# A change to a kernel

A Trainium2 kernel in raw Bass. Each change is traced through the code before it is run; then its result is given, and at the end why.

## The inputs

From the reference program:

~~~python
D_MODEL = 1024
BATCH = 1
SEQ = 512
DEPTH = 2
D_MIX = D_MODEL
A_WIDTH = D_MIX // 2
B_WIDTH = D_MIX - A_WIDTH
A_HEADS = 4
A_HEAD_DIM = A_WIDTH // A_HEADS
CHUNK = 128
B_HEADS = 4
B_VAL_DIM = B_WIDTH // B_HEADS
B_KEY_DIM = B_VAL_DIM // 2
QK_WIDTH = B_HEADS * B_KEY_DIM
GATE_RANK = 16
GATE_NORMALIZER = 16.0
N_IN = 2 * A_WIDTH + 2 * QK_WIDTH + 2 * B_WIDTH + 2 * GATE_RANK
D_FF = 2816
CONV_WIDTH = 3
EPS = 1e-6
kernel_name = "hybrid_gmlp_gla_convffn_encoder"
_drawn_inputs = setup_inputs
def setup_inputs(seed: int = 0) -> dict:
    key = jax.random.key(seed)
    ks = jax.random.split(key, 20)
    f32 = jnp.float32
    nrm = lambda k, shape, scale: jax.random.normal(k, shape, f32) * scale
    return {
        "x": nrm(ks[0], (BATCH, SEQ, D_MODEL), 1.0),
        "g_mix": 1.0 + nrm(ks[1], (DEPTH, D_MODEL), 0.02),
        "w_in": nrm(ks[2], (DEPTH, D_MODEL, N_IN), D_MODEL ** -0.5),
        "w_s": nrm(ks[3], (DEPTH, A_HEADS, CHUNK, CHUNK), CHUNK ** -0.5),
        "b_s": 1.0 + nrm(ks[4], (DEPTH, A_HEADS, CHUNK), 0.1),
        "ln_g": 1.0 + nrm(ks[5], (DEPTH, A_HEADS, A_HEAD_DIM), 0.02),
        "ln_b": nrm(ks[6], (DEPTH, A_HEADS, A_HEAD_DIM), 0.02),
        "w_gate_f": nrm(ks[7], (DEPTH, GATE_RANK, QK_WIDTH), GATE_RANK ** -0.5),
        "b_gate_f": nrm(ks[8], (DEPTH, QK_WIDTH), 0.1),
        "w_gate_b": nrm(ks[9], (DEPTH, GATE_RANK, QK_WIDTH), GATE_RANK ** -0.5),
        "b_gate_b": nrm(ks[10], (DEPTH, QK_WIDTH), 0.1),
        "g_gla": 1.0 + nrm(ks[11], (DEPTH, B_HEADS, B_VAL_DIM), 0.02),
        "w_out": nrm(ks[12], (DEPTH, D_MIX, D_MODEL), D_MIX ** -0.5),
        "g_ffn": 1.0 + nrm(ks[13], (DEPTH, D_MODEL), 0.02),
        "w_up": nrm(ks[14], (DEPTH, D_MODEL, 2 * D_FF), D_MODEL ** -0.5),
        "conv_w": nrm(ks[15], (DEPTH, CONV_WIDTH, 2 * D_FF), CONV_WIDTH ** -0.5),
        "conv_b": nrm(ks[16], (DEPTH, 2 * D_FF), 0.02),
        "w_down": nrm(ks[17], (DEPTH, D_FF, D_MODEL), D_FF ** -0.5),
        "g_final": 1.0 + nrm(ks[18], (D_MODEL,), 0.02),
    }
def setup_inputs(seed=0):
    import zlib
    import numpy as np
    out = dict(_drawn_inputs(seed))
    spreads = {}
    factors = {'ln_g': 4.7,
     'ln_b': 4.745,
     'b_gate_f': 3.6,
     'b_gate_b': 3.343,
     'g_gla': 5.315,
     'g_ffn': 2.988,
     'conv_b': 3.093,
     'g_final': 2.906}
    for name, (base, spread) in spreads.items():
        noise = np.random.default_rng([zlib.crc32(name.encode()), seed]).standard_normal(out[name].shape)
        drawn = base * np.exp(spread * noise) if base else spread * noise
        out[name] = __import__('jax').numpy.asarray(drawn.astype(out[name].dtype))
    for name, factor in factors.items():
        out[name] = (out[name] * factor).astype(out[name].dtype)
    return out
~~~

## The kernel

This version passes the check below. Parts that the changes do not touch are left out, as marked.

~~~python
from contextlib import ExitStack
import concourse.bass as bass
from concourse import mybir
F32 = mybir.dt.float32
F32R = mybir.dt.float32r
U32 = mybir.dt.uint32
ALU = mybir.AluOpType
AXIS = mybir.AxisListType
ACT = mybir.ActivationFunctionType
P = 128
D, S, DEPTH = 1024, 512, 2
KT = D // P
CH = S // P
HEADS, DK = 4, 64
RANK = 16
DFF = 2816
FT = DFF // P
FULL_PARTS = 2
LAST_TILES = FT - FULL_PARTS * KT
EPS = 1e-6
RING = 4
SLAB = KT * P
N_K, N_Q, N_VB, N_VA, N_U, N_G, N_OUT = 0, 2, 4, 8, 12, 16, 20
N_FFN = N_OUT + KT
PART = 3 * KT
N_LAST = N_FFN + FULL_PARTS * PART
NS = N_LAST + 2 * LAST_TILES + KT
assert NS % RING == 0 and N_FFN % RING == 0 and N_LAST % RING == 0 and LAST_TILES % 2 == 0
HALVES = (slice(0, S // 2), slice(S // 2, S))
H = S // 2
KP = KT // 2
QUADS = KT // RING
# ... lines 33 to 45 left out
def encoder(nc, xT, slabs, rank_w, gate_w, gate_b, spatial_w, spatial_b, ln_gb, gains, gla_gain, conv, consts, outT):
    with ExitStack() as ctx:
        def sb(name, shape, dt=F32):
            return ctx.enter_context(nc.sbuf_tensor(name, shape, dt))
        def sem(name):
            return ctx.enter_context(nc.semaphore(name))
# ... lines 52 to 54 left out
        feat_hi = sb("feat_hi", [P, 4 * S], F32R)
        feat_lo = sb("feat_lo", [P, 4 * S], F32R)
        with nc.sbuf_tensor("u", [P, 4 * S], F32) as u:
            pass
        feat2_hi = sb("feat2_hi", [P, 4 * S], F32R)
        with nc.sbuf_tensor("va", [P, 4 * S], F32) as va:
            pass
        feat2_lo = sb("feat2_lo", [P, 4 * S], F32R)
        w_raw = sb("w_raw", [P, RING * SLAB])
        w_hi = sb("w_hi", [P, RING * SLAB], F32R)
# ... lines 65 to 68 left out
        t_hi = sb("t_hi", [P, KP * 3 * H], F32R)
        t_lo = sb("t_lo", [P, KP * 3 * H], F32R)
        sb("arena_last", [P, 3 * S])
        sum_s2 = sb("sum_s2", [P, SLAB])
# ... lines 73 to 76 left out
        RW = KT * 2 * RANK
# ... lines 78 to 86 stand in the diff
        consts_sb = sb("consts_sb", [P, 2 * P])
# ... lines 88 to 101 left out
        ident, after = (consts_sb[:, i * P:(i + 1) * P] for i in range(2))
        def slot(i, n=1):
            return arena[:, i * S:(i + n) * S]
# ... lines 105 to 114 left out
        sq = [slot(12 + i) for i in range(8)]
        vb = [slot(16 + t) for t in range(4)]
# ... lines 117 to 123 stand in the diff
        y = [bank[:, :] for bank in side_banks]
        silu_of = [y[0], y[2]]
        gated = [y[1], y[3]]
# ... lines 127 to 140 left out
        def rank_of(L):
            raw = rank_raw[:, bass.ds(L * RW, RW)].rearrange("p (k r) -> p k r", k=KT)
# ... lines 143 to 146 left out
        raw_part = [[sem(f"raw_part{j}_{part}") for part in range(2)] for j in range(2)]
        hi_part = [sem(f"hi_part{j}") for j in range(2)]
        lo_part = [sem(f"lo_part{j}") for j in range(2)]
        gains_loaded, par_loaded = sem("gains_loaded"), sem("par_loaded")
        rank_loaded, vec_loaded = sem("rank_loaded"), sem("vec_loaded")
        raw_loaded = [sem(f"raw_loaded{i}") for i in range(RING)]
        hi_done, lo_done = sem("hi_done"), sem("lo_done")
        group_used = sem("group_used")
        acc_ready = sem("acc_ready")
        side_ready = sem("side_ready")
# ... lines 157 to 187 left out
        feat_hi_done, feat_ready = sem("feat_hi_done"), sem("feat_ready")
        x_done = sem("x_done")
        y_ready, centre_done, taps_done = sem("y_ready"), sem("centre_done"), sem("taps_done")
        silu_done, gated_done = sem("silu_done"), sem("gated_done")
# ... lines 192 to 198 stand in the diff
        waits_passed = sem("waits_passed")
        NF = KT + FT
        NX = 4 * KT
        NY = 2 * FT
        def on_its_own(eng):
# ... lines 204 to 211 stand in the diff
            eng.dma_start(x[:, first * S:(first + n) * S].rearrange("p (k s) -> p k s", k=n),
# ... lines 213 to 215 left out
        def _(sp):
            def load_slab(L, q, j):
                sp.wait_ge(lo_done, L * NS + q * RING + (j + 1))
                sp.dma_start(w_raw[:, j * SLAB:(j + 1) * SLAB],
                             slabs[bass.ds(L * NS + q * RING + j, 1), :, :].rearrange("o p n -> (o p) n")
                             ).then_inc(raw_loaded[j], 16)
# ... lines 222 to 238 left out
            with sp.Fori(0, DEPTH) as L:
# ... lines 240 to 242 left out
                with sp.If(L < 1):
# ... lines 244 to 246 left out
                    sp.dma_start(gate_b_sb[:, :], gate_b).then_inc(vec_loaded, 16)
                for dst, src in (
                        (gate_sb[:, :], gate_w[bass.ds(L, 1), :, :].rearrange("o p n -> (o p) n")),
                        (spatial_sb[:, :], spatial_w[bass.ds(L, 1), :, :].rearrange("o p n -> (o p) n")),
# ... lines 251 to 259 stand in the diff
                sp.dma_start(outT[first * P:(first + n) * P, w].rearrange("(k p) s -> p k s", p=P),
                             slot(12 + first, n).rearrange("p (k s) -> p k s", k=n)[:, :, w]
# ... lines 262 to 267 left out
        def _(pool):
# ... lines 269 to 284 left out
            def low_slabs(L, first, end):
                with pool.Fori(L * (NS // RING) + first // RING, L * (NS // RING) + end // RING) as q:
                    for j in range(RING):
                        pool.wait_ge(hi_done, q * RING + (j + 1))
                        low(j, raw(j)).then_inc(lo_done, 1)
# ... lines 290 to 318 stand in the diff
        def _(act):
            def split_hi(j):
                w = slice(j * SLAB, (j + 1) * SLAB)
                act.activation(w_hi[:, w], w_raw[:, w], ACT.Copy).then_inc(hi_done, 1)
# ... lines 323 to 325 left out
            def gain_hi(m, r):
                act.activation(xg_hi[:, bass.ds(m * S, S)], x[:, bass.ds(m * S, S)], ACT.Copy,
                               scale=gains_sb[:, bass.ds(r * KT + m, 1)]).then_inc(xg_hi_done, 1)
# ... lines 329 to 390 left out
            with act.Fori(0, DEPTH) as L:
# ... lines 392 to 528 left out
                def up_quad(slab, tile, feat):
                    for b in range(2):
                        f = L * FT + tile + b
                        for v in range(2):
# ... lines 533 to 536 left out
                            act.activation(z[j], y[j], ACT.Identity,
                                           scale=conv_sb[:, bass.ds(coef + 1, 1)],
                                           bias=conv_sb[:, bass.ds(coef + 3, 1)]).then_inc(centre_done, 1)
                            act.wait_ge(raw_loaded[j], 16 * (L * (NS // RING)) + 4 * slab + 32)
                            split_hi(j)
                            if v == 0:
                                act.wait_ge(taps_done, f * 4 + 2)
                                act.activation(silu_of[b], z[j], ACT.Silu).then_inc(silu_done, 1)
# ... lines 545 to 617 stand in the diff
                    with act.If(L * NS + (slab + m + RING) < DEPTH * NS):
                        act.wait_ge(raw_loaded[j], 16 * (L * (NS // RING)) + 4 * slab + 16 * (m // RING) + 32)
# ... lines 620 to 639 stand in the diff
                act.activation(ln_std[:, 0:1], ones[:, 0:1], ACT.Sqrt)
# ... lines 641 to 665 left out
        def _(dve):
# ... lines 667 to 706 left out
            with dve.Fori(0, DEPTH) as L:
# ... lines 708 to 883 left out
                def up_quad(slab, tile, feat, feat_lo_of):
# ... lines 885 to 888 left out
                    for b in range(2):
                        f = L * FT + tile + b
                        for v in range(2):
# ... lines 892 to 900 left out
                            for tap, to, of in ((0, z[j][:, 1:S], y[j][:, 0:S - 1]),
                                                (2, z[j][:, 0:S - 1], y[j][:, 1:S])):
                                dve.scalar_tensor_tensor(out=to, in0=of,
                                                         scalar=conv_sb[:, bass.ds(coef + tap, 1)], in1=to,
                                                         op0=ALU.mult, op1=ALU.add).then_inc(taps_done, 1)
                                dve.wait_ge(taps_done, f * 4 + (2 * v + tap // 2 + 1))
# ... lines 907 to 914 stand in the diff
                    def taps(b, v):
                        j = 2 * b + v
                        coef = ((f + b) * 2 + v) * 4
                        dve.wait_ge(centre_done, (f + b) * 2 + v + 1)
                        dve.wait_ge(y_ready, (f + b) * 2 + v + 1)
                        for tap, to, of in ((0, z[j][:, 1:S], y[j][:, 0:S - 1]),
                                            (2, z[j][:, 0:S - 1], y[j][:, 1:S])):
                            dve.scalar_tensor_tensor(out=to, in0=of,
                                                     scalar=conv_sb[:, bass.ds(coef + tap, 1)], in1=to,
                                                     op0=ALU.mult, op1=ALU.add).then_inc(taps_done, 1)
                            dve.wait_ge(taps_done, (f + b) * 4 + (2 * v + tap // 2 + 1))
# ... lines 926 to 945 stand in the diff
                    dve.tensor_tensor(t1, gated[0][:, H:S], even_copy, ALU.subtract).then_inc(t_done, 1)
                    taps(1, 0)
# ... lines 948 to 1032 stand in the diff
                def last_down(m):
                    add_to_x(L * NS + (m + N_LAST + 2 * LAST_TILES), m, m % RING)
# ... lines 1035 to 1090 left out
        def _(pe):
# ... lines 1092 to 1132 left out
            for L in range(DEPTH):
# ... lines 1134 to 1314 left out
                with pe.Fori(0, KT // RING) as q:
                    for j in (1, 2, 3):
# ... lines 1317 to 1319 left out
                        if j == 1:
                            project_pair(feat, KT, (feat_ready, L * NF))
                        else:
                            project(j, feat)
# ... lines 1324 to 1330 stand in the diff
                            pe.wait_ge(ssq_added, (L * 2 + 2) * KT)
# ... lines 1332 to 1346 left out
                def unit(bank, slot_of, pairs, moving, first):
                    for k in pairs:
                        for r in range(2):
                            a = slot_of * SLAB + r * (SLAB // 2) + k * P
                            xh, xl = moving(k)
                            out = acc[bank][:, r * H:(r + 1) * H]
                            pe.matmul(out, w_hi[:, a:a + P], xh, start=(first and k == 0 and r == 0), stop=False,
                                      skip_group_check=True)
                            pe.matmul(out, w_hi[:, a:a + P], xl, start=False, stop=False, skip_group_check=True)
                            last = pe.matmul(out, w_lo[:, a:a + P], xh, start=False, stop=(k == KP - 1),
                                             skip_group_check=True)
                    return last
# ... lines 1359 to 1368 left out
                b11, t1, b21, b22 = part_of(0, 0), part_of(0, 1), part_of(1, 0), part_of(1, 1)
# ... lines 1370 to 1426 stand in the diff
                    tiles = KT if part < FULL_PARTS else LAST_TILES
                    slab = N_FFN + part * PART
# ... lines 1429 to 1499 left out
    slabs = []
# ... lines 1501 to 1507 left out
        for first in range(0, FT, KT):
# ... lines 1509 to 1517 left out
    slabs = np.stack(slabs)
# ... lines 1519 to 1547 left out
~~~

## The check

Each version is built for the chip and then run in the instruction-level simulator with its race detector on. The run must end, and the outputs must be finite and agree with the reference within bounds. A version can fail by a data race, a semaphore race, a deadlock, NaN or inf, wrong values, a read of memory that it has not written, or a refusal by the build. The simulator fills memory that was never written with NaN and refuses most reads of bytes that still belong to an earlier tile.

## Change 1, to the kernel above

~~~diff
--- before.py
+++ after.py
@@ -78,9 +78,9 @@
         rank_split = sb("rank_split", [P, KT * P], F32R)
         gate_sb = sb("gate_sb", [P, 4 * P])
         gate_b_sb = sb("gate_b_sb", [P, DEPTH * 4])
-        spatial_sb = sb("spatial_sb", [P, HEADS * P])
-        spatial_b_sb = sb("spatial_b_sb", [P, HEADS * P])
-        ln_sb = sb("ln_sb", [P, 2 * HEADS * P])
+        mixer_sb = sb("mixer_sb", [P, 4 * HEADS * P])
+        spatial_sb, spatial_b_sb = mixer_sb[:, 0:HEADS * P], mixer_sb[:, HEADS * P:2 * HEADS * P]
+        ln_sb = mixer_sb[:, 2 * HEADS * P:4 * HEADS * P]
         gains_sb = sb("gains_sb", [P, (2 * DEPTH + 1) * KT])
         gla_sb = sb("gla_sb", [P, DEPTH * HEADS])
         conv_sb = sb("conv_sb", [P, DEPTH * FT * 8])
@@ -117,7 +117,8 @@
         mt = vb
         state = arena[:, 20 * S:23 * S].rearrange("p (s d r e) -> p s d r e", s=3, d=2, r=2)
         z = [slot(i) for i in range(4)]
-        sum_s1, sum_s4 = slot(4, 2), slot(6, 2)
+        sum_s4, sum_s1 = mixer_sb[:, 0:SLAB], mixer_sb[:, SLAB:2 * SLAB]
+        second_raw = {1: slot(4, 2), 3: slot(6, 2)}
         t_raw, even_copy = slot(20, 2), slot(22)[:, 0:H]
         acc = [ctx.enter_context(nc.psum_tensor(f"acc{i}", [P, S], F32)) for i in range(RING)]
         side_banks = [ctx.enter_context(nc.psum_tensor(f"side{i}", [P, S], F32)) for i in range(RING)]
@@ -192,7 +193,8 @@
         final_done, out_stored = sem("final_done"), sem("out_stored")
         half_ready, x_half_done = sem("half_ready"), sem("x_half_done")
         sq_half_done, ssq_half_done = sem("sq_half_done"), sem("ssq_half_done")
-        hi_sum, lo_sum, sum_done = sem("hi_sum"), sem("lo_sum"), sem("sum_done")
+        hi_sum, lo_sum = sem("hi_sum"), sem("lo_sum")
+        sum_done, sum_done_pool = sem("sum_done"), sem("sum_done_pool")
         unit_done, unit_added = sem("unit_done"), sem("unit_added")
         even_copied, t2_done, t_done = sem("even_copied"), sem("t2_done"), sem("t_done")
         t_hi_done, t_ready = sem("t_hi_done"), sem("t_ready")
@@ -204,8 +206,10 @@
             eng.sem_inc(waits_passed, 1)
         def raw(j):
             return w_raw[:, j * SLAB:(j + 1) * SLAB]
-        def quad_at(L, part, g):
-            return L * (FULL_PARTS * QUADS) + part * QUADS + g, part * PART + (N_FFN + 2 * KT + g * RING)
+        def raw_of(g, j):
+            return second_raw[j] if g and j in second_raw else raw(j)
+        def quads_at(L, part):
+            return L * FULL_PARTS + part, part * PART + (N_FFN + 2 * KT)
         def load_x(eng, g):
             first, n = X_GROUPS[g][0], len(X_GROUPS[g])
             rows = xT[first * P:(first + n) * P, :].rearrange("(k p) s -> p k s", p=P)
@@ -251,9 +255,25 @@
                         (spatial_b_sb[:, :], spatial_b[bass.ds(L, 1), :].broadcast_to([P, HEADS * P])),
                         (ln_sb[:, :], ln_gb[bass.ds(L, 1), :].broadcast_to([P, 2 * HEADS * P]))):
                     sp.dma_start(dst, src).then_inc(par_loaded, 16)
-                with sp.Fori(1, NS // RING) as q:
-                    for j in range(RING):
-                        load_slab(L, q, j)
+                def load_groups(first, end):
+                    with sp.Fori(first, end) as q:
+                        for j in range(RING):
+                            load_slab(L, q, j)
+                def load_second_quad(part):
+                    _, slab = quads_at(L, part)
+                    n = L * NS + slab + RING
+                    for j in (1, 3, 0, 2):
+                        if j not in second_raw:
+                            sp.wait_ge(lo_done, n + j + 1)
+                        sp.dma_start(raw_of(1, j), slabs[bass.ds(n + j, 1), :, :].rearrange("o p n -> (o p) n")
+                                     ).then_inc(raw_loaded[j], 16)
+                before = 1
+                for part in range(FULL_PARTS):
+                    second = (quads_at(0, part)[1] + RING) // RING
+                    load_groups(before, second)
+                    load_second_quad(part)
+                    before = second + 1
+                load_groups(before, NS // RING)
             def store(half, first, n):
                 w = HALVES[half]
                 sp.wait_ge(final_done, half * KT + first + n)
@@ -290,29 +310,51 @@
             def low(slot_of, source):
                 w = slice(slot_of * SLAB, (slot_of + 1) * SLAB)
                 return pool.tensor_tensor(w_lo[:, w], source, w_hi[:, w].bitcast(F32), ALU.subtract)
-            def low_quad(L, part, g):
-                n, slab = quad_at(L, part, g)
-                pool.wait_ge(hi_sum, 3 * n + 1)
+            def low_quads(L, part):
+                m, slab = quads_at(L, part)
+                n = L * NS + slab
+                pool.wait_ge(hi_sum, 6 * m + 1)
                 low(0, raw(0)).then_inc(lo_sum, 1)
-                pool.wait_ge(hi_sum, 3 * n + 2)
+                pool.wait_ge(raw_loaded[1], 16 * (n // RING) + 16)
+                pool.wait_ge(raw_loaded[3], 16 * (n // RING) + 16)
+                if m:
+                    pool.wait_ge(sum_done, 6 * m)
+                pool.tensor_tensor(sum_s1, raw(1), raw(3), ALU.add).then_inc(sum_done_pool, 1)
+                pool.wait_ge(sum_done_pool, 2 * m + 1)
+                pool.tensor_tensor(sum_s2[:, :], sum_s1, raw(0), ALU.subtract).then_inc(sum_done_pool, 1)
+                pool.wait_ge(hi_sum, 6 * m + 2)
                 low(1, sum_s1).then_inc(lo_sum, 1)
-                pool.wait_ge(hi_done, L * NS + slab + 1)
-                pool.wait_ge(sum_done, 4 * n + 4)
+                pool.wait_ge(hi_done, n + 1)
+                pool.wait_ge(sum_done, 6 * m + 2)
                 low(2, sum_s2[:, :]).then_inc(lo_done, 1)
-                pool.wait_ge(hi_sum, 3 * n + 3)
+                pool.wait_ge(hi_sum, 6 * m + 3)
                 low(3, raw(2)).then_inc(lo_sum, 1)
-                pool.wait_ge(hi_done, L * NS + slab + 2)
+                pool.wait_ge(hi_done, n + 2)
                 low(0, raw(1)).then_inc(lo_done, 1)
-                pool.wait_ge(hi_done, L * NS + slab + 3)
+                pool.wait_ge(hi_done, n + 3)
                 low(1, sum_s4).then_inc(lo_done, 1)
-                pool.wait_ge(hi_done, L * NS + slab + 4)
+                pool.wait_ge(hi_done, n + 4)
                 low(2, raw(3)).then_inc(lo_done, 1)
+                pool.wait_ge(hi_sum, 6 * m + 4)
+                low(3, raw(0)).then_inc(lo_sum, 1)
+                pool.wait_ge(hi_sum, 6 * m + 5)
+                low(1, sum_s1).then_inc(lo_sum, 1)
+                pool.wait_ge(hi_sum, 6 * m + 6)
+                low(0, raw(2)).then_inc(lo_sum, 1)
+                pool.wait_ge(hi_done, n + 5)
+                pool.wait_ge(sum_done, 6 * m + 6)
+                low(2, sum_s2[:, :]).then_inc(lo_done, 1)
+                pool.wait_ge(hi_done, n + 6)
+                low(3, second_raw[1]).then_inc(lo_done, 1)
+                pool.wait_ge(hi_done, n + 7)
+                low(1, sum_s4).then_inc(lo_done, 1)
+                pool.wait_ge(hi_done, n + 8)
+                low(2, second_raw[3]).then_inc(lo_done, 1)
             for L in range(DEPTH):
                 before = RING if L == 0 else 0
                 for part in range(FULL_PARTS):
                     low_slabs(L, before, N_FFN + part * PART + 2 * KT)
-                    for g in range(QUADS):
-                        low_quad(L, part, g)
+                    low_quads(L, part)
                     before = N_FFN + (part + 1) * PART
                 low_slabs(L, before, NS)
         @block.scalar
@@ -545,73 +587,106 @@
                         act.wait_ge(gated_done, f + 1)
                         on_its_own(act)
                         act.activation(feat(b), gated[b], ACT.Copy).then_inc(feat_hi_done, 1)
-                def up_pair(slab, tile, stage, even, odd, t_of, split):
+                def raw_at(j, slab):
+                    act.wait_ge(raw_loaded[j], 16 * (L * (NS // RING)) + 4 * slab + 16)
+                def unit_hi(slot_of, source, done):
+                    act.activation(w_hi[:, slot_of * SLAB:(slot_of + 1) * SLAB], source, ACT.Copy).then_inc(done, 1)
+                def up_pair(slab, tile, stage, even, odd, t_of, down=None):
                     f = L * FT + tile
-                    for b in range(2):
-                        for v in range(2):
-                            j = 2 * b + v
-                            coef = ((f + b) * 2 + v) * 4
-                            act.wait_ge(y_ready, (f + b) * 2 + v + 1)
-                            on_its_own(act)
-                            act.activation(z[j], y[j], ACT.Identity,
-                                           scale=conv_sb[:, bass.ds(coef + 1, 1)],
-                                           bias=conv_sb[:, bass.ds(coef + 3, 1)]).then_inc(centre_done, 1)
-                            split(j)
-                            if j == 2:
-                                act.wait_ge(t_done, stage * 2 + 1)
-                                on_its_own(act)
-                                act.activation(even(H), t_raw[:, 0:H], ACT.Copy).then_inc(t_hi_done, 1)
-                            if v == 0:
-                                act.wait_ge(taps_done, (f + b) * 4 + 2)
-                                act.activation(silu_of[b], z[j], ACT.Silu).then_inc(silu_done, 1)
-                        if b == 0:
-                            act.wait_ge(gated_done, f + 1)
-                            act.activation(even_copy, gated[0][:, 0:H], ACT.Copy).then_inc(even_copied, 1)
-                            act.activation(even(0), gated[0][:, 0:H], ACT.Copy).then_inc(feat_hi_done, 1)
+                    def centre(b, v):
+                        j = 2 * b + v
+                        coef = ((f + b) * 2 + v) * 4
+                        act.wait_ge(y_ready, (f + b) * 2 + v + 1)
+                        on_its_own(act)
+                        act.activation(z[j], y[j], ACT.Identity,
+                                       scale=conv_sb[:, bass.ds(coef + 1, 1)],
+                                       bias=conv_sb[:, bass.ds(coef + 3, 1)]).then_inc(centre_done, 1)
+                    def silu(b):
+                        act.wait_ge(taps_done, (f + b) * 4 + 2)
+                        act.activation(silu_of[b], z[2 * b], ACT.Silu).then_inc(silu_done, 1)
+                    def next_hi(j):
+                        raw_at(j, slab + RING)
+                        split_hi(j)
+                    if down is not None:
+                        m, first = down
+                    centre(0, 0)
+                    if down is None:
+                        next_hi(0)
+                    else:
+                        raw_at(0, first)
+                        unit_hi(0, raw(0), hi_sum)
+                    silu(0)
+                    centre(0, 1)
+                    if down is None:
+                        next_hi(1)
+                    else:
+                        act.wait_ge(sum_done_pool, 2 * m + 1)
+                        unit_hi(1, sum_s1, hi_sum)
+                    act.wait_ge(gated_done, f + 1)
+                    act.activation(even_copy, gated[0][:, 0:H], ACT.Copy).then_inc(even_copied, 1)
+                    act.activation(even(0), gated[0][:, 0:H], ACT.Copy).then_inc(feat_hi_done, 1)
+                    centre(1, 0)
+                    act.wait_ge(t_done, stage * 2 + 1)
+                    on_its_own(act)
+                    act.activation(even(H), t_raw[:, 0:H], ACT.Copy).then_inc(t_hi_done, 1)
+                    if down is None:
+                        next_hi(2)
+                    else:
+                        act.wait_ge(sum_done_pool, 2 * m + 2)
+                        unit_hi(2, sum_s2[:, :], hi_done)
+                    silu(1)
+                    if down is None:
+                        centre(1, 1)
+                        next_hi(3)
+                    else:
+                        act.wait_ge(acc_ready, L * NS + slab + RING)
+                        raw_at(2, first)
+                        unit_hi(3, raw(2), hi_sum)
+                        centre(1, 1)
+                        act.wait_ge(unit_done, 14 * m + 1)
+                        act.wait_ge(sum_done, 6 * m + 2)
+                        unit_hi(0, raw(1), hi_done)
                     act.wait_ge(t_done, stage * 2 + 2)
                     on_its_own(act)
                     act.activation(odd, gated[1], ACT.Copy).then_inc(feat_hi_done, 1)
                     act.activation(t_of, t_raw[:, H:4 * H], ACT.Copy).then_inc(t_hi_done, 1)
-                def raw_at(j, slab):
-                    act.wait_ge(raw_loaded[j], 16 * (L * (NS // RING)) + 4 * slab + 16)
-                def unit_hi(slot_of, source, done):
-                    act.activation(w_hi[:, slot_of * SLAB:(slot_of + 1) * SLAB], source, ACT.Copy).then_inc(done, 1)
-                def first_units(n, slab, j):
-                    if j == 0:
-                        raw_at(0, slab)
-                        unit_hi(0, raw(0), hi_sum)
-                    elif j == 1:
-                        act.wait_ge(sum_done, 4 * n + 1)
-                        unit_hi(1, sum_s1, hi_sum)
-                    elif j == 2:
-                        act.wait_ge(sum_done, 4 * n + 2)
-                        unit_hi(2, sum_s2[:, :], hi_done)
-                    else:
-                        raw_at(2, slab)
-                        unit_hi(3, raw(2), hi_sum)
-                def last_units(n, slab):
-                    act.wait_ge(unit_done, 7 * n + 1)
-                    act.wait_ge(sum_done, 4 * n + 4)
-                    unit_hi(0, raw(1), hi_done)
-                    act.wait_ge(unit_done, 7 * n + 2)
+                def down_quads(part):
+                    m, slab = quads_at(L, part)
+                    act.wait_ge(unit_done, 14 * m + 2)
                     unit_hi(1, sum_s4, hi_done)
-                    act.wait_ge(unit_done, 7 * n + 3)
+                    act.wait_ge(unit_done, 14 * m + 3)
                     unit_hi(2, raw(3), hi_done)
-                def down_quads(part):
-                    n, slab = quad_at(L, part, 0)
-                    last_units(n, slab)
-                    act.wait_ge(unit_done, 7 * n + 5)
-                    first_units(n + 1, slab + RING, 0)
-                    first_units(n + 1, slab + RING, 1)
-                    act.wait_ge(unit_done, 7 * n + 6)
-                    first_units(n + 1, slab + RING, 3)
-                    act.wait_ge(unit_done, 7 * n + 7)
-                    first_units(n + 1, slab + RING, 2)
-                    last_units(n + 1, slab + RING)
-                    for j in range(RING):
-                        act.wait_ge(unit_done, 7 * n + (12, 13, 14, 14)[j])
-                        raw_at(j, slab + 2 * RING)
-                        split_hi(j)
+                    act.wait_ge(unit_done, 14 * m + 4)
+                    raw_at(0, slab + RING)
+                    unit_hi(3, raw(0), hi_sum)
+                    act.wait_ge(unit_done, 14 * m + 5)
+                    act.wait_ge(sum_done, 6 * m + 3)
+                    unit_hi(1, sum_s1, hi_sum)
+                    act.wait_ge(unit_done, 14 * m + 6)
+                    raw_at(2, slab + RING)
+                    unit_hi(0, raw(2), hi_sum)
+                    act.wait_ge(unit_done, 14 * m + 7)
+                    act.wait_ge(sum_done, 6 * m + 5)
+                    unit_hi(2, sum_s2[:, :], hi_done)
+                    act.wait_ge(unit_done, 14 * m + 8)
+                    unit_hi(3, second_raw[1], hi_done)
+                    act.wait_ge(unit_done, 14 * m + 9)
+                    act.wait_ge(sum_done, 6 * m + 6)
+                    unit_hi(1, sum_s4, hi_done)
+                    act.wait_ge(unit_done, 14 * m + 10)
+                    raw_at(3, slab + RING)
+                    unit_hi(2, second_raw[3], hi_done)
+                    act.wait_ge(unit_done, 14 * m + 11)
+                    raw_at(0, slab + 2 * RING)
+                    split_hi(0)
+                    act.wait_ge(unit_done, 14 * m + 13)
+                    raw_at(1, slab + 2 * RING)
+                    split_hi(1)
+                    act.wait_ge(unit_done, 14 * m + 14)
+                    raw_at(2, slab + 2 * RING)
+                    split_hi(2)
+                    raw_at(3, slab + 2 * RING)
+                    split_hi(3)
                 def last_down(slab, m, next_first):
                     j = m % RING
                     act.wait_ge(acc_ready, L * NS + slab + (m + 1))
@@ -620,20 +695,16 @@
                         split_hi(j)
                     emit(m, j, L * 2 + 2, (x_done, L * NX + (m + NX - KT + 1 + RING)), not next_first)
                 with act.Fori(0, FULL_PARTS) as part:
-                    def stage_of(half, dst, q, split):
-                        up_pair(part * PART + q * RING + (N_FFN + half * 8), part * KT + q * 2 + half * 4,
-                                L * (FULL_PARTS * KP) + part * KP + q + half * 2,
-                                lambda at: dst[:, bass.ds(q * (2 * S) + at, H)], dst[:, bass.ds(q * (2 * S) + S, S)],
-                                t_hi[:, bass.ds((q + half * 2) * (3 * H), 3 * H)], split)
-                    def next_slab(half, q):
-                        def split(j):
-                            raw_at(j, part * PART + q * RING + (N_FFN + half * 8 + RING))
-                            split_hi(j)
-                        return split
-                    with act.Fori(0, 2) as q:
-                        stage_of(0, feat_hi, q, next_slab(0, q))
-                    stage_of(1, feat2_hi, 0, next_slab(1, 0))
-                    stage_of(1, feat2_hi, 1, lambda j: first_units(*quad_at(L, part, 0), j))
+                    def stage_of(k, down=None):
+                        hi, at = (feat_hi, feat2_hi)[k // 2], (k % 2) * 2 * S
+                        up_pair(part * PART + (N_FFN + k * RING), part * KT + 2 * k,
+                                L * (FULL_PARTS * KP) + part * KP + k,
+                                lambda a: hi[:, at + a:at + a + H], hi[:, at + S:at + 2 * S],
+                                t_hi[:, k * 3 * H:(k + 1) * 3 * H], down)
+                    stage_of(0)
+                    stage_of(1)
+                    stage_of(2)
+                    stage_of(3, quads_at(L, part))
                     down_quads(part)
                 for q in range(LAST_TILES // 2):
                     up_quad(N_LAST + q * RING, FULL_PARTS * KT + 2 * q, lambda b: featT(True, 2 * q + b))
@@ -907,8 +978,26 @@
                         dve.wait_ge(silu_done, f + 1)
                         dve.tensor_tensor(gated[b], silu_of[b], z[2 * b + 1], ALU.mult).then_inc(gated_done, 1)
                     low_part(1)
-                def up_pair(slab, tile, stage, hi, lo, t_at, sums, added):
-                    f = L * FT + tile
+                def pair_parts(k):
+                    hi, lo = (feat_hi, feat2_hi)[k // 2], (feat_lo, feat2_lo)[k // 2]
+                    at = (k % 2) * 2 * S
+                    return (lambda a, n: hi[:, at + a:at + a + n]), (lambda a, n: lo[:, at + a:at + a + n])
+                def odd_low(part, k):
+                    hi, lo = pair_parts(k)
+                    t_at = slice(k * 3 * H, (k + 1) * 3 * H)
+                    stage = L * (FULL_PARTS * KP) + part * KP + k
+                    dve.wait_ge(feat_hi_done, L * NF + part * KT + (KT + 2 * k + 2))
+                    dve.tensor_tensor(lo(S, S), gated[1], hi(S, S).bitcast(F32), ALU.subtract).then_inc(feat_ready, 1)
+                    dve.wait_ge(t_hi_done, stage * 2 + 2)
+                    dve.tensor_tensor(t_lo[:, t_at], t_raw[:, H:4 * H], t_hi[:, t_at].bitcast(F32),
+                                      ALU.subtract).then_inc(t_ready, 1)
+                def up_pair(part, k):
+                    f = L * FT + part * KT + 2 * k
+                    slab = part * PART + (N_FFN + k * RING)
+                    stage = L * (FULL_PARTS * KP) + part * KP + k
+                    hi, lo = pair_parts(k)
+                    t1, t2, t3, t4 = (t_raw[:, i * H:(i + 1) * H] for i in range(4))
+                    m, first = quads_at(L, part)
                     def scale(j):
                         dve.wait_ge(acc_ready, L * NS + slab + (j + 1))
                         dve.tensor_tensor(y[j], acc[j][:, :], rstdT[:, :], ALU.mult).then_inc(y_ready, 1)
@@ -926,20 +1015,19 @@
                     def gate(b):
                         dve.wait_ge(silu_done, f + b + 1)
                         dve.tensor_tensor(gated[b], silu_of[b], z[2 * b + 1], ALU.mult).then_inc(gated_done, 1)
-                    t1, t2, t3, t4 = (t_raw[:, i * H:(i + 1) * H] for i in range(4))
                     scale(0)
+                    if k:
+                        odd_low(part, k - 1)
                     taps(0, 0)
-                    if sums is not None:
-                        sums(1)
-                        sums(2)
                     scale(1)
                     taps(0, 1)
                     gate(0)
-                    if sums is not None:
-                        sums(4)
-                        sums(3)
+                    if k == KP - 1:
+                        dve.wait_ge(sum_done_pool, 2 * m + 2)
+                        dve.wait_ge(raw_loaded[2], 16 * (L * (NS // RING)) + 4 * first + 16)
+                        dve.tensor_tensor(sum_s4, raw(2), sum_s2[:, :], ALU.subtract).then_inc(sum_done, 1)
                     scale(2)
-                    dve.wait_ge(feat_hi_done, L * NF + tile + (KT + 1))
+                    dve.wait_ge(feat_hi_done, L * NF + part * KT + (KT + 2 * k + 1))
                     dve.tensor_tensor(lo(0, H), gated[0][:, 0:H], hi(0, H).bitcast(F32),
                                       ALU.subtract).then_inc(feat_ready, 1)
                     dve.wait_ge(even_copied, stage + 1)
@@ -948,85 +1036,64 @@
                     dve.wait_ge(t_hi_done, stage * 2 + 1)
                     dve.tensor_tensor(lo(H, H), t1, hi(H, H).bitcast(F32), ALU.subtract).then_inc(t_ready, 1)
                     scale(3)
+                    if k == KP - 1:
+                        dve.tensor_tensor(raw(1), raw(0), raw(1), ALU.subtract).then_inc(sum_done, 1)
                     taps(1, 1)
                     gate(1)
                     dve.wait_ge(gated_done, f + 2)
                     dve.tensor_tensor(t2, gated[1][:, H:S], t1, ALU.subtract).then_inc(t2_done, 1)
                     dve.wait_ge(t2_done, stage + 1)
-                    dve.tensor_tensor(t3, t2, gated[0][:, 0:H], ALU.subtract)
-                    dve.tensor_tensor(t4, gated[1][:, 0:H], t2, ALU.subtract).then_inc(t_done, 1)
-                    if added is not None:
-                        added()
-                    dve.wait_ge(feat_hi_done, L * NF + tile + (KT + 2))
-                    dve.tensor_tensor(lo(S, S), gated[1], hi(S, S).bitcast(F32), ALU.subtract).then_inc(feat_ready, 1)
-                    dve.wait_ge(t_hi_done, stage * 2 + 2)
-                    dve.tensor_tensor(t_lo[:, t_at], t_raw[:, H:4 * H], t_hi[:, t_at].bitcast(F32),
-                                      ALU.subtract).then_inc(t_ready, 1)
-                def sums_of(part, g):
-                    n, slab = quad_at(L, part, g)
-                    def loaded(j):
-                        dve.wait_ge(raw_loaded[j], 16 * (L * (NS // RING)) + 4 * slab + 16)
-                    def make(which):
-                        if which == 1:
-                            loaded(1)
-                            loaded(3)
-                            if g:
-                                dve.wait_ge(lo_sum, 3 * n - 1)
-                            dve.tensor_tensor(sum_s1, raw(1), raw(3), ALU.add).then_inc(sum_done, 1)
-                        elif which == 2:
-                            loaded(0)
-                            dve.wait_ge(sum_done, 4 * n + 1)
-                            if g:
-                                dve.wait_ge(lo_done, L * NS + slab + 1)
-                            dve.tensor_tensor(sum_s2[:, :], sum_s1, raw(0), ALU.subtract).then_inc(sum_done, 1)
-                        elif which == 4:
-                            loaded(2)
-                            dve.wait_ge(sum_done, 4 * n + 2)
-                            if g:
-                                dve.wait_ge(lo_done, L * NS + slab + 3)
-                            dve.tensor_tensor(sum_s4, raw(2), sum_s2[:, :], ALU.subtract).then_inc(sum_done, 1)
-                        else:
-                            dve.tensor_tensor(raw(1), raw(0), raw(1), ALU.subtract).then_inc(sum_done, 1)
-                    return make
+                    dve.tensor_tensor(t4, gated[1][:, 0:H], t2, ALU.subtract)
+                    dve.tensor_tensor(t3, t2, gated[0][:, 0:H], ALU.subtract).then_inc(t_done, 1)
                 def add_unit(g, i, half, bank, n_units, done, before=None):
                     if before is not None:
                         dve.wait_ge(unit_added, before)
                     dve.wait_ge(unit_done, n_units)
-                    to = x[:, g * RING * S:(g + 1) * RING * S].rearrange("p (r i s) -> p r i s", r=2, i=2)
-                    to = to[:, :, i, half * H:(half + 1) * H]
-                    dve.tensor_tensor(to, to, acc[bank][:, :].rearrange("p (r s) -> p r s", r=2),
-                                      ALU.add).then_inc(done, 1)
+                    to = x[:, g * RING * S:(g + 1) * RING * S].rearrange("p (r i t s) -> p r i t s", r=2, i=2, t=2)
+                    of = acc[bank][:, :].rearrange("p (r s) -> p r s", r=2)
+                    if half is None:
+                        to, of = to[:, :, i, :, :], of.unsqueeze(2).broadcast_to([P, 2, 2, H])
+                    else:
+                        to = to[:, :, i, half, :]
+                    dve.tensor_tensor(to, to, of, ALU.add).then_inc(done, 1)
+                def down_quads(part):
+                    m, slab = quads_at(L, part)
+                    n = L * NS + slab
+                    units, added = 14 * m, 6 * m
+                    loads = 16 * (L * (NS // RING)) + 4 * slab + 32
+                    add_unit(0, 0, 0, 0, units + 1, unit_added)
+                    odd_low(part, KP - 1)
+                    add_unit(0, 1, 1, 1, units + 2, unit_added)
+                    dve.wait_ge(raw_loaded[1], loads)
+                    dve.wait_ge(raw_loaded[3], loads)
+                    dve.wait_ge(lo_sum, 6 * m + 2)
+                    dve.tensor_tensor(sum_s1, second_raw[1], second_raw[3], ALU.add).then_inc(sum_done, 1)
+                    add_unit(0, 0, 1, 0, units + 3, unit_added)
+                    dve.wait_ge(raw_loaded[0], loads)
+                    dve.tensor_tensor(second_raw[1], raw(0), second_raw[1], ALU.subtract).then_inc(sum_done, 1)
+                    add_unit(0, 0, 0, 2, units + 4, x_done, added + 1)
+                    dve.wait_ge(sum_done, 6 * m + 3)
+                    dve.wait_ge(lo_done, n + 1 + RING)
+                    dve.tensor_tensor(sum_s2[:, :], sum_s1, raw(0), ALU.subtract).then_inc(sum_done, 1)
+                    add_unit(0, 0, 1, 1, units + 5, x_done, added + 3)
+                    dve.wait_ge(raw_loaded[2], loads)
+                    dve.wait_ge(sum_done, 6 * m + 5)
+                    dve.wait_ge(lo_done, n + 3 + RING)
+                    dve.tensor_tensor(sum_s4, raw(2), sum_s2[:, :], ALU.subtract).then_inc(sum_done, 1)
+                    add_unit(0, 1, None, 0, units + 6, x_done, added + 2)
+                    dve.wait_ge(x_done, L * NX + part * KT + (KT + RING + 3))
+                    add_unit(0, 1, 0, 2, units + 7, x_done)
+                    add_unit(1, 0, 0, 3, units + 8, unit_added)
+                    add_unit(1, 1, 1, 1, units + 9, unit_added)
+                    add_unit(1, 0, 1, 3, units + 10, unit_added)
+                    add_unit(1, 0, 0, 2, units + 11, x_done, added + 4)
+                    add_unit(1, 1, 1, 3, units + 12, x_done, added + 5)
+                    add_unit(1, 0, 1, 1, units + 13, x_done, added + 6)
+                    add_unit(1, 1, 0, 3, units + 14, x_done)
                 with dve.Fori(0, FULL_PARTS) as part:
-                    def stage_of(half, hi, lo, q, sums=None, added=None):
-                        up_pair(part * PART + q * RING + (N_FFN + half * 8), part * KT + q * 2 + half * 4,
-                                L * (FULL_PARTS * KP) + part * KP + q + half * 2,
-                                lambda at, n: hi[:, bass.ds(q * (2 * S) + at, n)],
-                                lambda at, n: lo[:, bass.ds(q * (2 * S) + at, n)],
-                                bass.ds((q + half * 2) * (3 * H), 3 * H), sums, added)
-                    n, _ = quad_at(L, part, 0)
-                    with dve.Fori(0, 2) as q:
-                        stage_of(0, feat_hi, feat_lo, q)
-                    stage_of(1, feat2_hi, feat2_lo, 0)
-                    stage_of(1, feat2_hi, feat2_lo, 1, sums_of(part, 0),
-                             lambda: add_unit(0, 0, 0, 0, 7 * n + 1, unit_added))
-                    add_unit(0, 1, 1, 1, 7 * n + 2, unit_added)
-                    add_unit(0, 0, 1, 0, 7 * n + 3, unit_added)
-                    add_unit(0, 0, 1, 1, 7 * n + 4, x_done, 3 * n + 3)
-                    add_unit(0, 1, 1, 0, 7 * n + 5, x_done, 3 * n + 2)
-                    make = sums_of(part, 1)
-                    make(1)
-                    add_unit(0, 0, 0, 2, 7 * n + 6, x_done, 3 * n + 1)
-                    make(2)
-                    make(4)
-                    make(3)
-                    add_unit(0, 1, 0, 0, 7 * n + 7, x_done)
-                    add_unit(1, 0, 0, 3, 7 * n + 8, unit_added)
-                    add_unit(1, 1, 1, 2, 7 * n + 9, unit_added)
-                    add_unit(1, 0, 1, 3, 7 * n + 10, unit_added)
-                    add_unit(1, 0, 0, 1, 7 * n + 11, x_done, 3 * n + 4)
-                    add_unit(1, 1, 1, 3, 7 * n + 12, x_done, 3 * n + 5)
-                    add_unit(1, 0, 1, 2, 7 * n + 13, x_done, 3 * n + 6)
-                    add_unit(1, 1, 0, 3, 7 * n + 14, x_done)
+                    for k in range(KP):
+                        up_pair(part, k)
+                    down_quads(part)
                 for q in range(LAST_TILES // 2):
                     up_quad(N_LAST + q * RING, FULL_PARTS * KT + 2 * q, lambda b: featT(True, 2 * q + b),
                             lambda b: featT(False, 2 * q + b))
@@ -1324,7 +1391,7 @@
                 def up_first(slab, x_before, with_scale):
                     for j in range(RING):
                         slab_wait(slab + j)
-                        pe.wait_ge(x_done, L * NX + (x_before + RING + j + 1 + RING))
+                        pe.wait_ge(x_done, L * NX + (x_before + RING + (j + 1 if with_scale or j != 1 else 3) + RING))
                         project(j, xg, ready=(xg_ready, L * 16 + KT) if with_scale and j == 0 else None)
                         if with_scale and j == 0:
                             pe.wait_ge(o_gated, L * 4 + 2)
@@ -1370,57 +1437,58 @@
                 t2, t3, t4 = t_part(2), t_part(3), t_part(4)
                 every_pair = range(KP)
                 def down_quads(part):
-                    n, slab = quad_at(L, part, 0)
+                    m, slab = quads_at(L, part)
+                    n = L * NS + slab + RING
                     feats = L * NF + KT + part * KT
-                    stages = 2 * KP * (L * FULL_PARTS + part)
+                    stages = 2 * KP * m
                     ys = L * NY + part * 2 * KT + 2 * KT - RING
                     xs = L * NX + RING + KT + part * KT
-                    pe.wait_ge(lo_sum, 3 * n + 1)
+                    pe.wait_ge(lo_sum, 6 * m + 1)
                     pe.wait_ge(y_ready, ys + 1)
                     pe.wait_ge(feat_ready, feats + KT - 1)
                     unit(0, 0, every_pair, b11, True).then_inc(unit_done, 1)
-                    pe.wait_ge(lo_sum, 3 * n + 2)
+                    pe.wait_ge(lo_sum, 6 * m + 2)
                     pe.wait_ge(y_ready, ys + 2)
                     pe.wait_ge(t_ready, stages + 2 * KP - 1)
                     unit(1, 1, every_pair, t1, True).then_inc(unit_done, 1)
-                    pe.wait_ge(lo_sum, 3 * n + 3)
+                    pe.wait_ge(lo_sum, 6 * m + 3)
                     pe.wait_ge(y_ready, ys + 3)
                     unit(2, 3, range(0, 2), b21, True)
-                    pe.wait_ge(lo_done, L * NS + slab + 1 + RING)
-                    pe.wait_ge(unit_added, 3 * n + 1)
+                    pe.wait_ge(lo_done, n + 1)
+                    pe.wait_ge(unit_added, 6 * m + 1)
                     unit(0, 2, range(0, 3), t2, False)
                     pe.wait_ge(t_ready, stages + 2 * KP)
                     unit(0, 2, range(3, 4), t2, False).then_inc(unit_done, 1)
-                    pe.wait_ge(lo_done, L * NS + slab + 3 + RING)
-                    pe.wait_ge(unit_added, 3 * n + 2)
                     pe.wait_ge(feat_ready, feats + KT)
+                    unit(2, 3, range(2, 4), b21, False).then_inc(unit_done, 1)
+                    pe.wait_ge(lo_done, n + 3)
+                    pe.wait_ge(unit_added, 6 * m + 2)
                     unit(1, 1, every_pair, b22, False).then_inc(unit_done, 1)
-                    pe.wait_ge(unit_added, 3 * n + 3)
+                    pe.wait_ge(unit_added, 6 * m + 3)
                     unit(0, 0, every_pair, t3, False).then_inc(unit_done, 1)
-                    unit(2, 3, range(2, 4), b21, False).then_inc(unit_done, 1)
-                    pe.wait_ge(lo_done, L * NS + slab + 4 + RING)
+                    pe.wait_ge(lo_done, n + 4)
+                    pe.wait_ge(x_done, xs + 1)
+                    unit(2, 2, every_pair, t4, True).then_inc(unit_done, 1)
+                    pe.sem_inc(acc_ready, RING)
+                    pe.wait_ge(lo_sum, 6 * m + 4)
+                    pe.wait_ge(y_ready, ys + 4)
+                    unit(3, 3, every_pair, b11, True).then_inc(unit_done, 1)
+                    pe.wait_ge(lo_sum, 6 * m + 5)
                     pe.wait_ge(x_done, xs + 2)
-                    unit(0, 2, every_pair, t4, False).then_inc(unit_done, 1)
-                    pe.sem_inc(acc_ready, RING)
-                    n, slab, xs = n + 1, slab + RING, xs + RING
-                    pe.wait_ge(lo_sum, 3 * n + 1)
-                    pe.wait_ge(y_ready, ys + 4)
-                    unit(3, 0, every_pair, b11, True).then_inc(unit_done, 1)
-                    pe.wait_ge(lo_sum, 3 * n + 2)
-                    pe.wait_ge(x_done, xs - RING + 3)
-                    unit(2, 1, every_pair, t1, True).then_inc(unit_done, 1)
-                    pe.wait_ge(lo_done, L * NS + slab + 1 + RING)
-                    pe.wait_ge(unit_added, 3 * n + 1)
+                    unit(1, 1, every_pair, t1, True).then_inc(unit_done, 1)
+                    pe.wait_ge(lo_done, n + 5)
+                    pe.wait_ge(unit_added, 6 * m + 4)
                     unit(3, 2, every_pair, t2, False).then_inc(unit_done, 1)
-                    pe.wait_ge(lo_sum, 3 * n + 3)
-                    unit(1, 3, every_pair, b21, True).then_inc(unit_done, 1)
-                    pe.wait_ge(lo_done, L * NS + slab + 2 + RING)
-                    pe.wait_ge(unit_added, 3 * n + 3)
-                    unit(3, 0, every_pair, t3, False).then_inc(unit_done, 1)
-                    pe.wait_ge(lo_done, L * NS + slab + 3 + RING)
-                    unit(2, 1, every_pair, b22, False).then_inc(unit_done, 1)
-                    pe.wait_ge(lo_done, L * NS + slab + 4 + RING)
-                    pe.wait_ge(x_done, xs + 2)
+                    pe.wait_ge(lo_sum, 6 * m + 6)
+                    pe.wait_ge(x_done, xs + 4)
+                    unit(2, 0, every_pair, b21, True).then_inc(unit_done, 1)
+                    pe.wait_ge(lo_done, n + 6)
+                    pe.wait_ge(unit_added, 6 * m + 6)
+                    unit(3, 3, every_pair, t3, False).then_inc(unit_done, 1)
+                    pe.wait_ge(lo_done, n + 7)
+                    unit(1, 1, every_pair, b22, False).then_inc(unit_done, 1)
+                    pe.wait_ge(lo_done, n + 8)
+                    pe.wait_ge(x_done, xs + 6)
                     unit(3, 2, every_pair, t4, False).then_inc(unit_done, 1)
                     pe.sem_inc(acc_ready, RING)
                 for part in range(FULL_PARTS + 1):
~~~

### Trace

1. Hunks in order.
- `mixer_sb` (2048 columns) replaces three tiles as views.
- `sum_s4`, `sum_s1` move onto `mixer_sb`; arena slots 4–7 become `second_raw`.
- Semaphore `sum_done_pool` is added.
- `raw_of` is added; `quads_at` replaces `quad_at`.
- SP: `load_groups` and `load_second_quad`.
- Pool: `low_quads` makes `sum_s1` and `sum_s2` of the first quad.
- ACT: `up_pair`, `down_quads` and the stage loop are unrolled and reordered.
- DVE: `odd_low` is deferred one stage; `add_unit` can broadcast a PSUM bank; new order of sums and adds.
- PE: a changed wait in `up_first`, new order and banks in `down_quads`.

2. Space. The three old tiles total 512 + 512 + 1024 columns, the same 2048 as `mixer_sb`. There is no growth.

3. `mixer_sb` aliasing. `sum_s4` covers the two spatial views and `sum_s1` covers `ln_sb`. Could the next layer's `par_loaded` DMAs hit them while live? SP first issues all of layer L's loads, the last waiting on `lo_done` for slabs after the second down quads, which Pool increments after its reads of both sums. ACT's reads precede those lows through `hi_sum`/`hi_done`. In the other direction Pool writes `sum_s1` only after `pool.wait_ge(hi_sum, 6 * m + 1)`, which ACT gives after a stage-3 `y_ready`, past the mixer. The mixer's own lines are left out.

4. SP arithmetic. `N_FFN` = 28, `PART` = 24, `N_LAST` = 76, `NS` = 96. Part 0: slab 44, second 12; groups 1..11, then group 12 by `load_second_quad`. Part 1: slab 68, second 18; groups 13..17, then 18, then 19..23. Every group is loaded once.

5. Refills of `raw(0)` and `raw(2)`. With n = L*96 + 48, `sp.wait_ge(lo_done, n + j + 1)` asks for the first and third `lo_done` of `low_quads`. Before the first, Pool waits `sum_done, 6 * m + 2`, so DVE's `raw(2)` and `raw(0)` reads are over. The third follows `low(3, raw(2))`, itself after ACT's `hi_sum` 3. These two refills are ordered.

6. Loads into `second_raw`. For j = 1 and 3 the branch `if j not in second_raw` skips the wait. Are arena slots 4–7 free? The last preceding wait is `load_slab(L, 11, 3)`: `lo_done` ≥ L*96 + 48, the low of slab 43. For part 1 that comes after part 0's `low(2, second_raw[3])` in Pool order. The data is free as far as the printed lines show; earlier arena users are left out.

7. The same two DMAs also increment `raw_loaded[1]` and `raw_loaded[3]`. Does anything make the previous DMA on those semaphores complete first? Layer 0, part 0, j = 1:
- `load_slab(L, 11, 1)` waits `lo_done` ≥ 46, the low of slab 41, and issues slab 45 into `raw(1)` with +16 on `raw_loaded[1]`.
- `load_slab(L, 11, 2)` and `(11, 3)` wait `lo_done` ≥ 47 and ≥ 48, the lows of slabs 42 and 43. Neither depends on slab 45 having landed.
- `load_second_quad(0)` then issues slab 49 into `second_raw[1]` with +16 on `raw_loaded[1]`, without a wait.
The first consumer of slab 45 is Pool: `pool.wait_ge(raw_loaded[1], 16 * (n // RING) + 16)` with n = 44, so 192. Eleven earlier loads make 176; slab 45 makes 192; slab 49 makes 208. With both in flight, engine completions of slab 49 can supply part of the 16 between 176 and 192. The Trainium skill's DMA page states that two in-flight DMAs sharing one semaphore allow exactly this, and that completion is not FIFO per issuing engine. Pool's `tensor_tensor(sum_s1, raw(1), raw(3), ...)` could then read `raw(1)` before it landed.

8. Does another line close it? SP waits on no `raw_loaded` value in the printed load paths. In `load_slab` generally, slab n waits for the low of slab n − 4, which implies that slab's load; that chain is what is missing here. For j = 3 it is tighter: slab 47 is issued, then slab 49, then slab 51 on `raw_loaded[3]`, with no wait after slab 47. Pool's wait of 192 on `raw_loaded[3]` can be met by either. The suspicion stands.

9. Later waits on these semaphores. DVE's `loads` = 208 needs both DMAs in full, so it is sound. The next `raw_loaded[1]` load, slab 53, waits `lo_done` ≥ 54, after the consumers. Only the 192-type wait of each part is ambiguous: j = 1 and j = 3, in two parts and two layers.

10. Deadlock in stage 3. ACT waits `unit_done, 14 * m + 1` before copying the odd half. PE's first unit needs `feats + KT - 1` = 7 features: stage 2's odd one comes from `odd_low(part, 2)` inside DVE's stage 3, and stage 3's even one precedes `scale(3)`. It also needs `lo_sum` 6m+1 and `y_ready` ys+1, both earlier. ACT's `sum_done` 6m+2 comes before DVE's `taps(1, 1)`. No cycle appears.

11. Slots of `w_hi` in the second quad: 3 after unit 4, 1 after 5, 0 after 6, 2 after 7, 3 after 8, 1 after 9, 2 after 10. PE uses slots 3,1,2,0,3,1,2 for units 8..14, and the refills at 11, 13, 14 follow the last use of each slot. The reuse is consistent.

12. PSUM banks. Unit 7 starts bank 2 after `x_done` xs+1, the read of unit 4. Unit 9 starts bank 1 after xs+2; unit 11 starts bank 2 after xs+4. In `up_first` j = 1 waits for the seventh add, which reads bank 1. Banks are read out before reuse.

13. Operands. The broadcast add has one PSUM input, and its view [P, 2, 2, 256] matches `to`. Pool's new sums touch SBUF only. DVE rewrites `sum_s1` after `lo_sum` 6m+2, `sum_s2` after the fifth `lo_done` condition, and `sum_s4` after the third; each covers the readers. `t4` precedes `t3`, which carries `t_done`.

14. Weighing. The one fault found is the pair of overlapping DMAs on `raw_loaded[1]` and on `raw_loaded[3]`, where Pool's wait for the first quad can be met by the second quad's increments. It is met first in layer 0, part 0. The values would likely come out right on an ordinary schedule, since the earlier load is old by then; the ordering is nevertheless absent. The forecast is a semaphore race. The remaining doubt is whether the detector treats loads of one queue as ordered.

Verdict before the run: it fails with a semaphore race (chance of passing: 27 in 100).

### Result

The version failed with a semaphore race.

~~~text
SemaphoreRace: Pool (I-396) waits for semaphore $119 raw_loaded1 >= 192, which can be met by SP (I-159) (incremented it to 192) and also by SP (I-186) (incremented it to 208): on hardware the wait may pass after either.
~~~

## Trying a fix

Steps 7 and 8 found this fault. I-396 is Pool's wait of 192 on `raw_loaded[1]`; I-159 is slab 45's load, and I-186 is slab 49's from `load_second_quad`. SP must see the first quad's count before issuing the second, for both j = 1 and j = 3.

~~~diff
--- before.py
+++ after.py
@@ -264,5 +264,7 @@
                     n = L * NS + slab + RING
                     for j in (1, 3, 0, 2):
-                        if j not in second_raw:
+                        if j in second_raw:
+                            sp.wait_ge(raw_loaded[j], 16 * (L * (NS // RING)) + 4 * slab + 16)
+                        else:
                             sp.wait_ge(lo_done, n + j + 1)
                         sp.dma_start(raw_of(1, j), slabs[bass.ds(n + j, 1), :, :].rearrange("o p n -> (o p) n")
~~~

With slab 44 the new wait is 192, and with slab 68 it is 288, each plus 384 per layer: the same counts as Pool's. The second increment is then ordered after the increments that Pool's wait counted. SP waits only for DMAs already issued, so no cycle arises, and no space is added. What remains is a hidden second fault, likeliest among the left-out users of arena slots 4 to 7 or of the mixer tiles. Chance of passing: 82 in 100.

The patched version passed the check.

The run confirms that the two SP waits remove the race for both semaphores and that no second fault was hidden, within the check; the patched version was not run on a chip. It cures the fault. What it gives up is having slabs 45 and 49, or 47 and 51, in flight together. The cause's "must" is too strong: separate semaphores would also keep the counts apart. The forecast's remaining risk was a guess about left-out lines.

## Why change 1 failed

The rule comes from the Trainium skill's DMA page: completion is not FIFO, and the engine increments of a later DMA can fill the count that a wait expects of an earlier one. Where a wait counts a DMA's increment, an uncounted increment is safe only when it is ordered after the wait or after the increments that the wait counted.

Before the change, `load_slab` made slab 49 wait for `lo_done` ≥ 50, given after slab 45 had been used. A chip is exposed as well: Pool could add a `raw(1)` that has only partly landed.

The trace in hindsight. Step 7 decided it, with the right cause, and step 8 rightly names the missing chain.

Step 13 is false at "`sum_s2` after the fifth `lo_done` condition". DVE waits `lo_done` ≥ n + 1 + RING = 49, the first increment of `low_quads`. That one follows `low(2, sum_s2[:, :])`, so the ordering conclusion holds.

Steps 3 and 6 rest on left-out mixer and arena lines. Step 4's group 0 and step 12's `x_before` also come from lines not shown.

The result settles step 14's doubt for this wait: the detector does not treat the increments of these two SP loads on `raw_loaded[1]` as ordered. The ambiguity on `raw_loaded[3]` is of the same form, and the patched version closes it by the same wait.

To carry over. When a change sends a DMA to a new buffer and drops the wait that guarded the old one, check whether that wait also kept two DMAs on one semaphore from being in flight together while a consumer waits for the earlier count.
